# A change to a kernel

A Trainium2 kernel in Tile. Each change is traced through the code before it is run; then its result is given, and at the end why.

## The inputs

From the reference program:

~~~python
D_MODEL = 1024
BATCH = 1
SEQ = 1024
DEPTH = 2
CHUNK = 64
Q_BLOCK = 128
MIX_WIDTH = D_MODEL
ATT_WIDTH = MIX_WIDTH // 2
REC_WIDTH = MIX_WIDTH - ATT_WIDTH
H_A = 4
D_A = ATT_WIDTH // (2 * H_A)
H_R = 4
D_K = REC_WIDTH // H_R
D_V = REC_WIDTH // H_R
D_FF = 4 * D_MODEL
NUM_BUCKETS = 32
MAX_DISTANCE = 128
IN_COLS = 3 * ATT_WIDTH + 4 * REC_WIDTH
EPS = 1e-6
NEG_INF = -1e30
kernel_name = "hymba_diffattn_hgrn2_trunk"
_drawn_inputs = setup_inputs
def setup_inputs(seed: int = 0) -> dict:
    key = jax.random.key(seed)
    ks = jax.random.split(key, 16)
    nrm = lambda k, shape, s: jax.random.normal(k, shape, jnp.float32) * s
    return {
        "x": nrm(ks[0], (BATCH, SEQ, D_MODEL), 1.0),
        "norm1_g": 1.0 + nrm(ks[1], (DEPTH, D_MODEL), 0.02),
        "w_in": nrm(ks[2], (DEPTH, D_MODEL, IN_COLS), D_MODEL ** -0.5),
        "lam_qk": nrm(ks[3], (DEPTH, 4, D_A), 0.1),
        "attn_norm_g": 1.0 + nrm(ks[4], (DEPTH, 2 * D_A), 0.02),
        "lb_logits": nrm(ks[5], (DEPTH, REC_WIDTH), 0.1),
        "hgrn_norm_g": 1.0 + nrm(ks[6], (DEPTH, D_V), 0.02),
        "w_out": nrm(ks[7], (DEPTH, MIX_WIDTH, D_MODEL), MIX_WIDTH ** -0.5),
        "norm2_g": 1.0 + nrm(ks[8], (DEPTH, D_MODEL), 0.02),
        "w_up": nrm(ks[9], (DEPTH, D_MODEL, D_FF), D_MODEL ** -0.5),
        "w_down": nrm(ks[10], (DEPTH, D_FF, D_MODEL), D_FF ** -0.5),
        "rel_bias": nrm(ks[11], (NUM_BUCKETS, H_A), 0.5),
        "final_g": 1.0 + nrm(ks[12], (D_MODEL,), 0.02),
    }
def setup_inputs(seed=0):
    import zlib
    import numpy as np
    out = dict(_drawn_inputs(seed))
    spreads = {}
    factors = {'attn_norm_g': 46.19,
     'lb_logits': 40.116,
     'hgrn_norm_g': 56.682,
     'final_g': 23.996,
     'norm2_g': 6.058}
    for name, (base, spread) in spreads.items():
        noise = np.random.default_rng([zlib.crc32(name.encode()), seed]).standard_normal(out[name].shape)
        drawn = base * np.exp(spread * noise) if base else spread * noise
        out[name] = __import__('jax').numpy.asarray(drawn.astype(out[name].dtype))
    for name, factor in factors.items():
        out[name] = (out[name] * factor).astype(out[name].dtype)
    return out
~~~

## The kernel

This version passes the check below.

~~~python
import math
from contextlib import ExitStack
import numpy as np
import concourse.bacc as _bacc
import concourse.bass as bass
import concourse.tile as tile
from concourse import bass_utils, mybir
from concourse._compat import with_exitstack
F32 = mybir.dt.float32
F32R = mybir.dt.float32r
I32 = mybir.dt.int32
AF = mybir.ActivationFunctionType
ALU = mybir.AluOpType
AX = mybir.AxisListType
PSUM = bass.MemoryType.PSUM
DRAM = bass.MemoryType.DRAM
P = 128
S = 1024
D = 1024
DEPTH = 2
NB = D // P
HALF = 512
NH = 4
FF = 4096
NF = FF // P
EPS = 1e-6
NUM_BUCKETS = 32
MAX_DISTANCE = 128
LINE = 1152
LEVELS = (64, 32, 16, 8, 4, 2)
MASK0 = 64 * len(LEVELS)
AQ, AK, AV, RQ, RF, RI, RG = (0, 512, 1024, 1536, 2048, 2560, 3072)
CLIP = -87.0
LAST = 2 * NH - 1
NTMP = 13
@with_exitstack
def trunk(ctx, tc, x, norm1_g, w_in, lam_qk, attn_norm_g, lb_logits, hgrn_norm_g,
          w_out, norm2_g, w_up, w_down, rel_bias, final_g, c_ident, c_hot, c_mask,
          out):
    nc = tc.nc
    V, A, G, T = nc.vector, nc.scalar, nc.gpsimd, nc.tensor
    dma = nc.sync.dma_start
    const = ctx.enter_context(tc.tile_pool(name="const", bufs=1))
    dram = ctx.enter_context(tc.tile_pool(name="dram", bufs=1, space=DRAM))
    hp = ctx.enter_context(tc.tile_pool(name="hp", bufs=1))
    wp = ctx.enter_context(tc.tile_pool(name="wp", bufs=2))
    tiny = ctx.enter_context(tc.tile_pool(name="tiny", bufs=4))
    rp = ctx.enter_context(tc.tile_pool(name="rp", bufs=1))
    sqp = ctx.enter_context(tc.tile_pool(name="sqp", bufs=1))
    tmpp = ctx.enter_context(tc.tile_pool(name="tmpp", bufs=NTMP))
    mmp = ctx.enter_context(tc.tile_pool(name="mmp", bufs=2, space=PSUM))
    psp = ctx.enter_context(tc.tile_pool(name="psp", bufs=6, space=PSUM))
    WIN_ENG = G
    def pst():
        return psp.tile([P, HALF], F32, tag="ps", name="ps")
    A.preload_act_table_set("natural_log_exp_and_others")
    def tmp():
        return tmpp.tile([P, HALF], F32, tag="tmp", name="tmp")
    ident = const.tile([P, P], F32, name="ident")
    dma(ident, c_ident)
    masks = const.tile([P, MASK0 + 64], I32, name="masks")
    dma(masks, c_mask)
    ones = const.tile([P, P], F32, name="ones")
    V.memset(ones, 1.0)
    mhalf = const.tile([P, 8], F32, name="mhalf")
    V.memset(mhalf, -0.5)
    keep = const.tile([P, HALF], F32, name="keep")
    V.memset(keep, 1.0)
    V.memset(keep.rearrange("p (c t) -> p c t", t=P)[:, :, 0:1], 0.0)
    rows = const.tile([44, P], F32, name="rows")
    dma(rows[0:16], norm1_g.rearrange("l (b p) -> (l b) p", p=P))
    dma(rows[16:32], norm2_g.rearrange("l (b p) -> (l b) p", p=P))
    dma(rows[32:34], attn_norm_g)
    dma(rows[34:36], hgrn_norm_g)
    dma(rows[36:44], lb_logits.rearrange("l (h p) -> (l h) p", p=P))
    cols = const.tile([P, 44], F32, name="cols")
    pc = pst()
    T.transpose(pc[:, :44], rows, ident[:44, :44])
    V.tensor_copy(cols, pc[:, :44])
    ag = const.tile([P, DEPTH], F32, name="ag")
    nlam = const.tile([P, DEPTH], F32, name="nlam")
    lbd = const.tile([P, NH], F32, name="lbd")
    V.tensor_tensor(lbd, cols[:, 40:44], cols[:, 36:40], op=ALU.subtract)
    lbt = const.tile([P, NH], F32, name="lbt")
    A.activation(lbt, lbd, AF.Abs)
    A.activation(lbt, lbt, AF.Exp, scale=-1.0)
    A.activation(lbt, lbt, AF.Ln, bias=1.0)
    lba = const.tile([P, NH], F32, name="lba")
    V.scalar_tensor_tensor(lba, lbd, 0.0, lbt, op0=ALU.min, op1=ALU.subtract)
    nlba = const.tile([P, NH], F32, name="nlba")
    V.tensor_scalar(nlba, lba, -1.0, None, op0=ALU.mult)
    lbc = const.tile([P, NH], F32, name="lbc")
    V.tensor_tensor(lbc, lba, lbd, op=ALU.subtract)
    line = dram.tile([NH, P, LINE], F32, name="line")
    line1 = dram.tile([NH, LINE], F32, name="line1")
    with tc.tile_pool(name="init", bufs=1) as ip:
        lq = ip.tile([P, DEPTH, 4, 64], F32, name="lq")
        dma(lq, lam_qk.rearrange("l a d -> (l a d)").partition_broadcast(P))
        for l in range(DEPTH):
            lam_init = 0.8 - 0.6 * math.exp(-0.3 * l)
            V.tensor_scalar(ag[:, l:l + 1], cols[:, 32 + l:33 + l], 1.0 - lam_init, None, op0=ALU.mult)
            es = []
            for j in range(2):
                pr = ip.tile([P, 64], F32, name="lampr")
                V.tensor_tensor(pr, lq[:, l, 2 * j], lq[:, l, 2 * j + 1], op=ALU.mult)
                sm = tiny.tile([P, 1], F32, name="lamsm")
                V.reduce_sum(sm, pr, axis=AX.X)
                e = tiny.tile([P, 1], F32, name="lame", bufs=4)
                A.activation(e, sm, AF.Exp)
                es.append(e)
            df = tiny.tile([P, 1], F32, name="lamdf")
            V.tensor_tensor(df, es[1], es[0], op=ALU.subtract)
            V.tensor_scalar(nlam[:, l:l + 1], df, -lam_init, None, op0=ALU.add)
        hot = ip.tile([32, LINE], F32, name="hot")
        dma(hot, c_hot)
        rb = ip.tile([32, NH], F32, name="rb")
        dma(rb, rel_bias)
        ls = ip.tile([NH, LINE], F32, name="ls")
        for j in range(3):
            pl = pst()
            T.matmul(pl[:NH, :384], rb, hot[:, 384 * j:384 * (j + 1)], start=True, stop=True)
            A.copy(ls[:, 384 * j:384 * (j + 1)], pl[:NH, :384])
        dma(line1, ls)
        for h in range(NH):
            dma(line[h], line1[h:h + 1].to_broadcast([P, LINE]))
    xs = dram.tile([P, NB, S], F32, name="xs")
    mx = dram.tile([P, NB, S], F32, name="mx")
    def h_tiles(b, hf):
        hi = hp.tile([P, HALF], F32R, tag=f"hh{b}_{hf}", name=f"hh{b}_{hf}")
        lo = hp.tile([P, HALF], F32R, tag=f"hl{b}_{hf}", name=f"hl{b}_{hf}")
        return hi, lo
    def split_scaled(src, g, b, hf):
        hi, lo = h_tiles(b, hf)
        A.activation(hi, src, AF.Copy, scale=g)
        V.scalar_tensor_tensor(lo, src, g, hi.bitcast(F32), op0=ALU.mult, op1=ALU.subtract)
        return hi, lo
    def weights(src, shape, eng=V):
        with tc.high_priority():
            st = wp.tile([P, 1024], F32, tag="wst", name="wst", bufs=3)
            sv = st.rearrange("p (a c) -> p a c", c=shape[1])
            dma(sv, src)
            hi = wp.tile([P, 1024], F32R, tag="whi", name="whi")
            A.copy(hi, st)
            lo = wp.tile([P, 1024], F32R, tag="wlo", name="wlo")
            eng.tensor_tensor(lo, st, hi.bitcast(F32), op=ALU.subtract)
        r = lambda t: t.rearrange("p (a c) -> p a c", c=shape[1])
        return r(hi), r(lo)
    def dense(w, hs, evac, halves=(0, 1), order=None):
        whi, wlo = w
        order = order or list(range(len(hs)))
        for hf in halves:
            ps = mmp.tile([P, HALF], F32, tag="mm", name="mm")
            n = 3 * len(order)
            i = 0
            for b in order:
                hi, lo = hs[b][hf]
                for lt, rt in ((whi, hi), (whi, lo), (wlo, hi)):
                    T.matmul(ps, lt[:, b], rt, start=(i == 0), stop=(i == n - 1))
                    i += 1
            with tc.high_priority():
                evac(hf, ps)
    def rstd(ss, n, scale):
        t = tiny.tile([P, n], F32, tag="rs", name="rs")
        V.tensor_scalar(t, ss, scale, EPS, op0=ALU.mult, op1=ALU.add)
        r = tiny.tile([P, n], F32, tag="rr", name="rr")
        G.tensor_tensor(r, t, mhalf[:, :n], op=ALU.pow)
        return r
    def row_scale(r4, hf):
        ps = pst()
        for c in range(4):
            dg = tiny.tile([P, P], F32, tag="dg", name="dg", bufs=2)
            V.tensor_scalar(dg, ident, r4[:, c:c + 1], None, op0=ALU.mult)
            T.matmul(ps[:, c * P:(c + 1) * P], ones, dg, start=(c == 0), stop=(c == 3),
                     skip_group_check=True)
        R = rp.tile([P, HALF], F32, tag=f"R{hf}", name=f"R{hf}")
        A.copy(R, ps)
        return R
    def norm_of(xt, hf):
        acc = sqp.tile([P, HALF], F32, tag="sqa", name="sqa", bufs=1)
        A.activation(acc, xt[0][hf], AF.Square)
        for b in range(1, NB):
            sq = sqp.tile([P, HALF], F32, tag="sq", name="sq", bufs=2)
            A.activation(sq, xt[b][hf], AF.Square)
            G.tensor_tensor(acc, acc, sq, op=ALU.add)
        ps = pst()
        for c in range(4):
            T.matmul(ps[:, c:c + 1], acc[:, c * P:(c + 1) * P], ones[:, 0:1], start=(c == 0),
                     stop=True, skip_group_check=True)
        return row_scale(rstd(ps[:, 0:4], 4, 1.0 / D), hf)
    hs = [[None, None] for _ in range(NB)]
    R1 = []
    with tc.tile_pool(name="xin", bufs=1) as xp:
        for hf in range(2):
            xt = []
            ss = tiny.tile([P, 4], F32, name="ss0")
            for c in range(4):
                t = xp.tile([P, D], F32, tag="xt", name="xt", bufs=6)
                r0 = hf * HALF + c * P
                dma(t, x[r0:r0 + P, :])
                xt.append(t)
                sq = xp.tile([P, D], F32, tag="sq0", name="sq0", bufs=2)
                A.activation(sq, t, AF.Square, accum_out=ss[:, c:c + 1])
            for b in range(NB):
                ps = pst()
                for c in range(4):
                    T.transpose(ps[:, c * P:(c + 1) * P], xt[c][:, b * P:(b + 1) * P], ident)
                xo = xp.tile([P, HALF], F32, tag="xo", name="xo", bufs=4)
                V.tensor_copy(xo, ps)
                hs[b][hf] = split_scaled(xo, cols[:, b:b + 1], b, hf)
                dma(xs[:, b, hf * HALF:(hf + 1) * HALF], xo)
            R1.append(row_scale(rstd(ss, 4, 1.0 / D), hf))
    def token_major(dst, ps, R):
        t = tmp()
        V.tensor_tensor(t, ps, R, op=ALU.mult)
        pv = pst()
        for c in range(4):
            T.transpose(pv[:, c * P:(c + 1) * P], t[:, c * P:(c + 1) * P], ident)
        A.copy(dst, pv)
    ms = {}
    def split(src, b, hf):
        hi, lo = h_tiles(b, hf)
        A.copy(hi, src)
        V.tensor_tensor(lo, src, hi.bitcast(F32), op=ALU.subtract)
        ms[b, hf] = (hi, lo)
    def hgrn(l, h, ap, st):
        Sp = None
        c_col = lbc[:, h:h + 1]
        for hf in range(2):
            rf, rq, vt, rg = (st[k][hf] for k in ("rf", "rq", "ri", "rg"))
            new = lambda tag, bufs=1, dt=F32: ap.tile([P, HALF], dt, tag=tag, name=tag, bufs=bufs)
            L = tmp()
            A.activation(L, rf, AF.Abs)
            A.activation(L, L, AF.Exp, scale=-1.0)
            A.activation(L, L, AF.Ln, bias=1.0)
            if l > 0:
                V.tensor_scalar(L, L, c_col, None, op0=ALU.subtract)
            lf = tmp()
            V.scalar_tensor_tensor(lf, rf, 0.0, L, op0=ALU.min, op1=ALU.subtract)
            u = rf
            V.scalar_tensor_tensor(u, rf, 0.0, L, op0=ALU.max, op1=ALU.add)
            if l > 0:
                A.activation(L, lf, AF.Abs, bias=nlba[:, h:h + 1])
                A.activation(L, L, AF.Exp, scale=-1.0)
                A.activation(L, L, AF.Ln, bias=1.0)
                V.scalar_tensor_tensor(lf, lf, lba[:, h:h + 1], L, op0=ALU.max, op1=ALU.add)
            bc = new("bc", 2)
            V.tensor_tensor_scan(bc, keep, lf, 0.0, op0=ALU.mult, op1=ALU.add)
            kk = tmp()
            A.activation(kk, u, AF.Exp, scale=-1.0)
            V.scalar_tensor_tensor(u, u, -1.0, bc, op0=ALU.mult, op1=ALU.subtract)
            for t in (rq, rg):
                cl = tmp()
                V.tensor_scalar(cl, t, CLIP, None, op0=ALU.max)
                A.activation(cl, cl, AF.Exp, scale=-1.0)
                A.activation(cl, cl, AF.Ln, bias=1.0)
                A.activation(cl, cl, AF.Exp, scale=-1.0)
                V.tensor_tensor(t, t, cl, op=ALU.mult)
            kd = tmp()
            for c in range(4):
                e = c * P + P - 1
                A.activation(kd[:, c * P:(c + 1) * P], u[:, c * P:(c + 1) * P], AF.Exp,
                             bias=bc[:, e:e + 1])
            pk = pst()
            for c in range(4):
                T.transpose(pk[:, c * P:(c + 1) * P], kd[:, c * P:(c + 1) * P], ident)
            kt = tmp()
            A.copy(kt, pk)
            eb = tiny.tile([P, 4], F32, tag="eb", name="eb")
            A.activation(eb, bc.rearrange("p (c t) -> p c t", t=P)[:, :, P - 1], AF.Exp)
            pds = pst()
            for c in range(4):
                sl = slice(c * P, (c + 1) * P)
                T.matmul(pds[:, sl], kt[:, sl], vt[:, sl], start=(c == 0), stop=True,
                         skip_group_check=True)
            v3 = lambda t, n: t.rearrange("p (c t) -> p c t", t=n)
            X = tmp()
            lf2 = lf.rearrange("p (j w) -> p j w", w=2)[:, :, 1]
            A.activation(X[:, 0:256], lf2, AF.Exp)
            V.tensor_tensor(X[:, 0:256], X[:, 0:256],
                            rq.rearrange("p (j w) -> p j w", w=2)[:, :, 1], op=ALU.mult)
            pd, px = pst(), pst()
            for c in range(4):
                sl = slice(c * P, (c + 1) * P)
                T.matmul(pd[:, sl], kk[:, sl], rq[:, sl], start=(c == 0), stop=True,
                         skip_group_check=True)
                T.matmul(px[:, c * 64:(c + 1) * 64], kk[:, sl], X[:, c * 64:(c + 1) * 64],
                         start=(c == 0), stop=True, skip_group_check=True)
            at = new("at", 2)
            V.tensor_tensor(v3(at, P), v3(pd, P), ident.unsqueeze(1).to_broadcast([P, 4, P]),
                            op=ALU.mult)
            at2 = at.rearrange("p (j w) -> p j w", w=2)[:, :, 1]
            V.copy_predicated(v3(at2, 64),
                              masks[:, MASK0:MASK0 + 64].unsqueeze(1).to_broadcast([P, 4, 64]),
                              v3(px[:, 0:256], 64))
            for li, hh in enumerate(LEVELS):
                X = tmp()
                v4 = lambda t: t.rearrange("p (b w h) -> p b w h", w=2, h=hh)
                nb = HALF // (2 * hh)
                ref = v4(bc)[:, :, 0, hh - 1:hh].to_broadcast([P, nb, hh])
                V.tensor_tensor(v4(X)[:, :, 0], v4(u)[:, :, 0], ref, op=ALU.add)
                V.tensor_tensor(v4(X)[:, :, 1], v4(bc)[:, :, 1], ref, op=ALU.subtract)
                A.activation(X, X, AF.Exp)
                V.tensor_tensor(v4(X)[:, :, 1], v4(X)[:, :, 1], v4(rq)[:, :, 1], op=ALU.mult)
                px = pst()
                if hh >= 32:
                    for b in range(nb):
                        p0 = 2 * hh * b % P
                        T.matmul(px[p0:p0 + hh, b * hh:(b + 1) * hh], v4(X)[:, b, 0],
                                 v4(X)[:, b, 1], start=(b == 0), stop=True,
                                 skip_group_check=True)
                    for p0 in range(0, P, 2 * hh):
                        q0 = p0 + hh
                        V.tensor_copy(v3(at, P)[p0:p0 + hh, :, q0:q0 + hh],
                                      v3(px[:, 0:256], 64)[p0:p0 + hh, :, p0 // 2:p0 // 2 + hh])
                    continue
                for c in range(4):
                    Xc = X[:, c * P:(c + 1) * P]
                    T.matmul(px[:, c * 64:(c + 1) * 64], Xc, v4(Xc)[:, :, 1],
                             start=(c == 0), stop=True, skip_group_check=True)
                mk = masks[:, li * 64:(li + 1) * 64]
                for c in range(4):
                    V.copy_predicated(
                        v4(at[:, c * P:(c + 1) * P])[:, :, 1],
                        mk.rearrange("p (b h) -> p b h", h=hh),
                        px[:, c * 64:(c + 1) * 64].rearrange("p (b h) -> p b h", h=hh))
            qe = tmp()
            A.activation(qe, bc, AF.Exp)
            V.tensor_tensor(qe, qe, rq, op=ALU.mult)
            po = pst()
            for c in range(4):
                sl = slice(c * P, (c + 1) * P)
                T.matmul(po[:, sl], at[:, sl], vt[:, sl], start=(c == 0), stop=(Sp is None),
                         skip_group_check=True)
                if Sp is not None:
                    T.matmul(po[:, sl], qe[:, sl], Sp, start=False, stop=True,
                             skip_group_check=True)
                Sn = ap.tile([P, P], F32, tag="S", name="S", bufs=3)
                if Sp is None:
                    V.tensor_copy(Sn, pds[:, sl])
                else:
                    V.scalar_tensor_tensor(Sn, Sp, eb[:, c:c + 1], pds[:, sl], op0=ALU.mult,
                                           op1=ALU.add)
                Sp = Sn
            finish(po, tiny.tile([P, 4], F32, tag="ssr", name="ssr"), None, 4 + h, hf,
                   lambda o, pt: V.scalar_tensor_tensor(o, pt, cols[:, 34 + l:35 + l], rg,
                                                        op0=ALU.mult, op1=ALU.mult))
    def finish(po, ss, r1, cb, hf, last):
        oc = tmp()
        for c in range(4):
            sl = slice(c * P, (c + 1) * P)
            A.activation(oc[:, sl], po[:, sl], AF.Square, accum_out=ss[:, c:c + 1])
        if r1 is not None:
            V.tensor_tensor(ss, ss, r1, op=ALU.mult)
            V.tensor_tensor(ss, ss, r1, op=ALU.mult)
        f = rstd(ss, 4, 1.0 / P)
        if r1 is not None:
            V.tensor_tensor(f, f, r1, op=ALU.mult)
        pt = pst()
        for c in range(4):
            sl = slice(c * P, (c + 1) * P)
            A.activation(oc[:, sl], po[:, sl], AF.Copy, scale=f[:, c:c + 1])
            T.transpose(pt[:, sl], oc[:, sl], ident)
        o = tmp()
        last(o, pt)
        if cb == LAST:
            split(o, cb, hf)
        else:
            dma(mx[:, cb, hf * HALF:(hf + 1) * HALF], o)
    def attention(l, h, ap, L, R, klo, vt):
        nt = ap.tile([P, S], F32, tag="nt", name="nt", bufs=1)
        lh = line[h].rearrange("p j -> (p j)")
        src = lh[127:127 + P * (LINE - 1)].rearrange("(p j) -> p j", j=LINE - 1)[:, 0:S]
        dma(nt, src)
        V.memset(nt[0:64, S - 64:S], 1e30)
        for hf in range(2):
            po = pst()
            r1 = tiny.tile([P, 4], F32, tag="r1", name="r1")
            ssa = tiny.tile([P, 4], F32, tag="ssa", name="ssa")
            for c in range(4):
                qb = 4 * hf + c
                nk = (qb + 1) * P
                off = S - P - P * qb
                qs = slice(qb * P, (qb + 1) * P)
                pieces = [(0, nk)] if nk <= 512 else [(0, nk // 2), (nk // 2, nk)]
                sms, sts = [], []
                for m in range(2):
                    s = ap.tile([P, S], F32, tag="s", name="s", bufs=3)
                    nm = None
                    lo_p = slice(64 * m, 64 * m + 64)
                    for (a, b) in pieces:
                        ps = pst()
                        w = max(b - a, 256)
                        T.matmul(ps[:, :w], L[m][:, qs], R[m][:, a:a + w], start=True, stop=False)
                        T.matmul(ps[:, :w], L[m][lo_p, qs], klo[lo_p, a:a + w], start=False,
                                 stop=True)
                        n2 = tiny.tile([P, 1], F32, tag="nm", name="nm", bufs=6)
                        V.tensor_tensor_reduce(s[:, a:b], ps[:, :b - a], nt[:, off + a:off + b],
                                               1.0, 3e38 if nm is None else nm, ALU.add, ALU.min,
                                               accum_out=n2)
                        nm = n2
                    sm = tiny.tile([P, 1], F32, tag="sm", name="sm", bufs=6)
                    A.activation(s[:, :nk], s[:, :nk], AF.Exp, bias=nm, scale=-1.0, accum_out=sm)
                    sms.append(sm)
                    sts.append(s)
                rc = tiny.tile([P, 1], F32, tag="rc", name="rc")
                V.reciprocal(rc, sms[1])
                cf = tiny.tile([P, 1], F32, tag="cf", name="cf")
                V.tensor_scalar(cf, rc, sms[0], nlam[:, l:l + 1], op0=ALU.mult, op1=ALU.mult)
                V.reciprocal(r1[:, c:c + 1], sms[0])
                p = sts[0]
                V.scalar_tensor_tensor(p[:, :nk], sts[1][:, :nk], cf, p[:, :nk], op0=ALU.mult,
                                       op1=ALU.add)
                for g in range(0, qb + 1, 4):
                    n = min(4, qb + 1 - g)
                    pt = pst()
                    for j in range(n):
                        T.transpose(pt[:, j * P:(j + 1) * P], p[:, (g + j) * P:(g + j + 1) * P],
                                    ident)
                    ptt = tmp()
                    A.copy(ptt[:, :n * P], pt[:, :n * P])
                    for j in range(n):
                        T.matmul(po[:, c * P:(c + 1) * P], ptt[:, j * P:(j + 1) * P],
                                 vt[:, (g + j) * P:(g + j + 1) * P],
                                 start=(c == 0 and g == 0 and j == 0), stop=(g + j == qb),
                                 skip_group_check=True)
            finish(po, ssa, r1, h, hf,
                   lambda o, pt: A.activation(o, pt, AF.Copy, scale=ag[:, l:l + 1]))
    x_fin = None
    for l in range(DEPTH):
        wl = w_in[l].rearrange("(b p) c -> p b c", p=P)
        rctx, actx, xctx, mctx = ExitStack(), ExitStack(), ExitStack(), ExitStack()
        rpool = rctx.enter_context(tc.tile_pool(name=f"rec{l}", bufs=1, side="right"))
        apool = actx.enter_context(tc.tile_pool(name=f"att{l}", bufs=1))
        for h in range(NH):
            ap = apool
            Lq = [ap.tile([P, S], F32R, tag=f"L{m}", name=f"L{m}") for m in range(2)]
            Rk = [ap.tile([P, S], F32R, tag=f"R{m}", name=f"R{m}") for m in range(2)]
            klo = ap.tile([P, S], F32R, tag="klo", name="klo")
            vt = ap.tile([P, S], F32, tag="vta", name="vta")
            def evq(hf, ps):
                sl = slice(hf * HALF, (hf + 1) * HALF)
                t = tmp()
                V.tensor_tensor(t, ps, R1[hf], op=ALU.mult)
                for m in range(2):
                    a, b = slice(64 * m, 64 * m + 64), slice(64 - 64 * m, 128 - 64 * m)
                    A.activation(Lq[m][a, sl], t[a], AF.Copy, scale=-0.125)
                    V.scalar_tensor_tensor(Lq[m][b, sl], t[a], -0.125,
                                           Lq[m][a, sl].bitcast(F32), op0=ALU.mult,
                                           op1=ALU.subtract)
            def evk(hf, ps):
                sl = slice(hf * HALF, (hf + 1) * HALF)
                t = tmp()
                V.tensor_tensor(t, ps, R1[hf], op=ALU.mult)
                for m in range(2):
                    a, b = slice(64 * m, 64 * m + 64), slice(64 - 64 * m, 128 - 64 * m)
                    A.copy(Rk[m][a, sl], t[a])
                    V.tensor_tensor(klo[a, sl], t[a], Rk[m][a, sl].bitcast(F32),
                                    op=ALU.subtract)
                    dma(Rk[m][b, sl].bitcast(F32), Rk[m][a, sl].bitcast(F32))
            def evv(hf, ps):
                token_major(vt[:, hf * HALF:(hf + 1) * HALF], ps, R1[hf])
            for base, ev in ((AQ, evq), (AK, evk), (AV, evv)):
                c0 = base + P * h
                dense(weights(wl[:, :, c0:c0 + P], (NB, P), WIN_ENG), hs, ev)
            attention(l, h, ap, Lq, Rk, klo, vt)
            ap = rpool
            st = {}
            for nm, base in (("rf", RF), ("rq", RQ), ("ri", RI), ("rg", RG)):
                st[nm] = [None, None]
                def ev(hf, ps, nm=nm, ap=ap):
                    t = ap.tile([P, HALF], F32, tag=nm, name=nm, bufs=2)
                    st[nm][hf] = t
                    if nm == "ri":
                        token_major(t, ps, R1[hf])
                    else:
                        V.tensor_tensor(t, ps, R1[hf], op=ALU.mult)
                c0 = base + P * h
                dense(weights(wl[:, :, c0:c0 + P], (NB, P), WIN_ENG), hs, ev)
            hgrn(l, h, ap, st)
        actx.close()
        xt = [[None, None] for _ in range(NB)]
        xp = xctx.enter_context(tc.tile_pool(name=f"x{l}", bufs=1))
        order = [0, 4, 1, 5, 2, 6, 3, 7]
        wo = w_out[l].rearrange("(b p) c -> p b c", p=P)
        hs2 = [[None, None] for _ in range(NB)]
        R2 = [None, None]
        mp = xp
        for hf in range(2):
            hsl = slice(hf * HALF, (hf + 1) * HALF)
            for i in range(0, NB, 2):
                bb = [b for b in order[i:i + 2] if b != LAST]
                st = wp.tile([P, 1024], F32, tag="wst", name="wst", bufs=3)
                for j, b in enumerate(bb):
                    dma(st[:, j * HALF:(j + 1) * HALF], mx[:, b, hsl])
                    split(st[:, j * HALF:(j + 1) * HALF], b, hf)
            if hf == 1:
                rctx.close()
                mp = mctx.enter_context(tc.tile_pool(name=f"mlp{l}", bufs=1))
            for b in range(NB):
                xt[b][hf] = mp.tile([P, HALF], F32, tag=f"x{b}_{hf}", name=f"x{b}_{hf}")
                dma(xt[b][hf], xs[:, b, hsl])
            mm = [[ms.get((b, 0)), ms.get((b, 1))] for b in range(NB)]
            for b in range(NB):
                def ev(hf, ps, b=b):
                    V.tensor_tensor(xt[b][hf], ps, xt[b][hf], op=ALU.add)
                dense(weights(wo[:, :, b * P:(b + 1) * P], (NB, P)), mm, ev, (hf,), order)
            for b in range(NB):
                g0 = 16 + 8 * l + b
                hs2[b][hf] = split_scaled(xt[b][hf], cols[:, g0:g0 + 1], b, hf)
            R2[hf] = norm_of(xt, hf)
        hs = hs2
        nhs = [[None, None] for _ in range(NB)]
        nR = [None, None]
        if l + 1 == DEPTH:
            fg = mp.tile([P, D], F32, name="fg")
            dma(fg, final_g.partition_broadcast(P))
        def leave(l, hf):
            if l + 1 < DEPTH:
                for b in range(NB):
                    g0 = 8 * (l + 1) + b
                    nhs[b][hf] = split_scaled(xt[b][hf], cols[:, g0:g0 + 1], b, hf)
                    dma(xs[:, b, hf * HALF:(hf + 1) * HALF], xt[b][hf])
                nR[hf] = norm_of(xt, hf)
                return
            for c in range(4):
                pp = [pst(), pst()]
                ss = tiny.tile([P, 2], F32, tag="ssf", name="ssf")
                for i in range(2):
                    for j in range(4):
                        T.transpose(pp[i][:, j * P:(j + 1) * P],
                                    xt[4 * i + j][hf][:, c * P:(c + 1) * P], ident)
                    A.activation(tmp(), pp[i], AF.Square, accum_out=ss[:, i:i + 1])
                sf = tiny.tile([P, 1], F32, tag="sf", name="sf")
                V.tensor_tensor(sf, ss[:, 0:1], ss[:, 1:2], op=ALU.add)
                r = rstd(sf, 1, 1.0 / D)
                r0 = hf * HALF + c * P
                for i in range(2):
                    isl = slice(i * HALF, (i + 1) * HALF)
                    ot = tmp()
                    V.scalar_tensor_tensor(ot, pp[i], r, fg[:, isl], op0=ALU.mult, op1=ALU.mult)
                    dma(out[r0:r0 + P, isl], ot)
        wu = w_up[l].rearrange("(b p) f -> p b f", p=P)
        wd = w_down[l].rearrange("(b p) d -> p b d", p=P)
        GF = 4
        for g in range(NF // GF):
            us = [[None, None] for _ in range(GF)]
            for j in range(GF):
                f = g * GF + j
                def ev(hf, ps, j=j):
                    t = tmp()
                    V.scalar_tensor_tensor(t, ps, 0.0, R2[hf], op0=ALU.max, op1=ALU.mult)
                    A.activation(t, t, AF.Square)
                    hi = mp.tile([P, HALF], F32R, tag=f"uh{j}_{hf}", name=f"uh{j}_{hf}")
                    A.copy(hi, t)
                    lo = mp.tile([P, HALF], F32R, tag=f"ul{j}_{hf}", name=f"ul{j}_{hf}")
                    V.tensor_tensor(lo, t, hi.bitcast(F32), op=ALU.subtract)
                    us[j][hf] = (hi, lo)
                dense(weights(wu[:, :, f * P:(f + 1) * P], (NB, P)), hs, ev)
            last = g == NF // GF - 1
            for hv in (((0,), (1,)) if last else ((0, 1),)):
                for b2 in range(NB // 2):
                    w = weights(wd[:, g * GF:(g + 1) * GF, b2 * 256:(b2 + 1) * 256], (GF, 256))
                    for b in (2 * b2, 2 * b2 + 1):
                        def ev(hf, ps, b=b):
                            V.tensor_tensor(xt[b][hf], ps, xt[b][hf], op=ALU.add)
                        o = (b % 2) * P
                        dense((w[0][:, :, o:o + P], w[1][:, :, o:o + P]), us, ev, hv)
                if last:
                    leave(l, hv[0])
        mctx.close()
        xctx.close()
        hs, R1 = nhs, nR
_INS = ("x", "norm1_g", "w_in", "lam_qk", "attn_norm_g", "lb_logits", "hgrn_norm_g", "w_out",
        "norm2_g", "w_up", "w_down", "rel_bias", "final_g")
def _constants():
    ident = np.eye(P, dtype=np.float32)
    rel = np.arange(LINE) - 1023
    half = NUM_BUCKETS // 2
    exact = half // 2
    n = np.abs(rel)
    nf = np.maximum(n, 1).astype(np.float32)
    large = exact + (np.log(nf / np.float32(exact)) / np.float32(math.log(MAX_DISTANCE / exact))
                     * np.float32(half - exact)).astype(np.int32)
    bucket = np.where(rel > 0, half, 0) + np.where(n < exact, n, np.minimum(large, half - 1))
    hot = np.where(np.arange(NUM_BUCKETS)[:, None] == bucket[None, :], -1.0, 0.0).astype(np.float32)
    s = np.arange(P)[:, None]
    j = np.arange(64)[None, :]
    mask = np.concatenate([((s // (2 * h) == j // h) & (s % (2 * h) < h)) for h in LEVELS + (1,)], 1)
    return {"c_ident": ident, "c_hot": hot, "c_mask": mask.astype(np.int32)}
def kernel(**inputs):
    arrays = {n: np.asarray(inputs[n]) for n in _INS}
    shape = arrays["x"].shape
    arrays["x"] = arrays["x"].reshape(S, D)
    arrays.update(_constants())
    nc = _bacc.Bacc("TRN2", target_bir_lowering=False, num_devices=1)
    aps = [nc.dram_tensor(n, list(a.shape), mybir.dt.from_np(a.dtype), kind="ExternalInput").ap()
           for n, a in arrays.items()]
    aps.append(nc.dram_tensor("out", [S, D], F32, kind="ExternalOutput").ap())
    with tile.TileContext(nc) as tc:
        trunk(tc, *aps)
    if not nc.is_finalized():
        nc.finalize()
    r = bass_utils.run_bass_kernel_spmd(nc, [arrays], core_ids=[0])
    return np.asarray(r.results[0]["out"]).reshape(shape)
~~~

## The check

Each version is built for the chip and then run in the instruction-level simulator with its race detector on. The run must end, and the outputs must be finite and agree with the reference within bounds. A version can fail by a data race, a semaphore race, a deadlock, NaN or inf, wrong values, a read of memory that it has not written, or a refusal by the build. The simulator fills memory that was never written with NaN and refuses most reads of bytes that still belong to an earlier tile. Tile gives a tile its slot at its first write; tiles of one tag take their slots in the order in which the code first writes them, while other ready work may be reordered; a deadlock over slots is found when the kernel is built. The race detector takes semaphore waits and drains, with what follows from them, as order. Queue order serves between TensorE's matmuls and transposes, except in the row-tile case below; on another engine it does not order a compute instruction's write after an earlier compute instruction's read, whatever the distance. It also counts as data races, when nothing orders them, two engines on one PSUM bank and 32-partition quadrant, reads included; two matmuls from different row tiles of one tiling mode into one bank and quadrant; and two Pool instructions in which different Q7 cores both read or both write the same 16 partitions, the cores being counted from each operand's start partition. A wait on an engine's compute instruction covers its earlier compute instructions. Most reads of SBUF or PSUM bytes last written under another tensor's name are refused, padding included.

## Change 1, to the kernel above

~~~diff
--- before.py
+++ after.py
@@ -32,7 +32,6 @@
 AQ, AK, AV, RQ, RF, RI, RG = (0, 512, 1024, 1536, 2048, 2560, 3072)
 CLIP = -87.0
 LAST = 2 * NH - 1
-NTMP = 13
 @with_exitstack
 def trunk(ctx, tc, x, norm1_g, w_in, lam_qk, attn_norm_g, lb_logits, hgrn_norm_g,
           w_out, norm2_g, w_up, w_down, rel_bias, final_g, c_ident, c_hot, c_mask,
@@ -47,15 +46,14 @@
     tiny = ctx.enter_context(tc.tile_pool(name="tiny", bufs=4))
     rp = ctx.enter_context(tc.tile_pool(name="rp", bufs=1))
     sqp = ctx.enter_context(tc.tile_pool(name="sqp", bufs=1))
-    tmpp = ctx.enter_context(tc.tile_pool(name="tmpp", bufs=NTMP))
     mmp = ctx.enter_context(tc.tile_pool(name="mmp", bufs=2, space=PSUM))
-    psp = ctx.enter_context(tc.tile_pool(name="psp", bufs=6, space=PSUM))
+    psp = ctx.enter_context(tc.tile_pool(name="psp", bufs=1, space=PSUM))
     WIN_ENG = G
-    def pst():
-        return psp.tile([P, HALF], F32, tag="ps", name="ps")
+    def pst(tag="pa"):
+        return psp.tile([P, HALF], F32, tag=tag, name=tag, bufs=3)
     A.preload_act_table_set("natural_log_exp_and_others")
-    def tmp():
-        return tmpp.tile([P, HALF], F32, tag="tmp", name="tmp")
+    def half(pool, tag, bufs):
+        return pool.tile([P, HALF], F32, tag=tag, name=tag, bufs=bufs)
     ident = const.tile([P, P], F32, name="ident")
     dma(ident, c_ident)
     masks = const.tile([P, MASK0 + 64], I32, name="masks")
@@ -209,10 +207,8 @@
                 hs[b][hf] = split_scaled(xo, cols[:, b:b + 1], b, hf)
                 dma(xs[:, b, hf * HALF:(hf + 1) * HALF], xo)
             R1.append(row_scale(rstd(ss, 4, 1.0 / D), hf))
-    def token_major(dst, ps, R):
-        t = tmp()
+    def token_major(dst, ps, R, t, pv):
         V.tensor_tensor(t, ps, R, op=ALU.mult)
-        pv = pst()
         for c in range(4):
             T.transpose(pv[:, c * P:(c + 1) * P], t[:, c * P:(c + 1) * P], ident)
         A.copy(dst, pv)
@@ -228,13 +224,13 @@
         for hf in range(2):
             rf, rq, vt, rg = (st[k][hf] for k in ("rf", "rq", "ri", "rg"))
             new = lambda tag, bufs=1, dt=F32: ap.tile([P, HALF], dt, tag=tag, name=tag, bufs=bufs)
-            L = tmp()
+            L = half(ap, "tr", 4)
             A.activation(L, rf, AF.Abs)
             A.activation(L, L, AF.Exp, scale=-1.0)
             A.activation(L, L, AF.Ln, bias=1.0)
             if l > 0:
                 V.tensor_scalar(L, L, c_col, None, op0=ALU.subtract)
-            lf = tmp()
+            lf = half(ap, "tr", 4)
             V.scalar_tensor_tensor(lf, rf, 0.0, L, op0=ALU.min, op1=ALU.subtract)
             u = rf
             V.scalar_tensor_tensor(u, rf, 0.0, L, op0=ALU.max, op1=ALU.add)
@@ -245,47 +241,58 @@
                 V.scalar_tensor_tensor(lf, lf, lba[:, h:h + 1], L, op0=ALU.max, op1=ALU.add)
             bc = new("bc", 2)
             V.tensor_tensor_scan(bc, keep, lf, 0.0, op0=ALU.mult, op1=ALU.add)
-            kk = tmp()
+            kk = half(ap, "tr", 4)
             A.activation(kk, u, AF.Exp, scale=-1.0)
             V.scalar_tensor_tensor(u, u, -1.0, bc, op0=ALU.mult, op1=ALU.subtract)
             for t in (rq, rg):
-                cl = tmp()
+                cl = half(ap, "tr", 4)
                 V.tensor_scalar(cl, t, CLIP, None, op0=ALU.max)
                 A.activation(cl, cl, AF.Exp, scale=-1.0)
                 A.activation(cl, cl, AF.Ln, bias=1.0)
                 A.activation(cl, cl, AF.Exp, scale=-1.0)
                 V.tensor_tensor(t, t, cl, op=ALU.mult)
-            kd = tmp()
+            kd = half(ap, "tr", 4)
             for c in range(4):
                 e = c * P + P - 1
                 A.activation(kd[:, c * P:(c + 1) * P], u[:, c * P:(c + 1) * P], AF.Exp,
                              bias=bc[:, e:e + 1])
-            pk = pst()
+            pk = pst("pr")
             for c in range(4):
                 T.transpose(pk[:, c * P:(c + 1) * P], kd[:, c * P:(c + 1) * P], ident)
-            kt = tmp()
+            kt = half(ap, "tr", 4)
             A.copy(kt, pk)
             eb = tiny.tile([P, 4], F32, tag="eb", name="eb")
             A.activation(eb, bc.rearrange("p (c t) -> p c t", t=P)[:, :, P - 1], AF.Exp)
-            pds = pst()
+            pds = pst("pr")
             for c in range(4):
                 sl = slice(c * P, (c + 1) * P)
                 T.matmul(pds[:, sl], kt[:, sl], vt[:, sl], start=(c == 0), stop=True,
                          skip_group_check=True)
+            Ss = []
+            for c in range(4):
+                sl = slice(c * P, (c + 1) * P)
+                Ss.append(Sp)
+                Sn = ap.tile([P, P], F32, tag="S", name="S", bufs=6)
+                if Sp is None:
+                    V.tensor_copy(Sn, pds[:, sl])
+                else:
+                    V.scalar_tensor_tensor(Sn, Sp, eb[:, c:c + 1], pds[:, sl], op0=ALU.mult,
+                                           op1=ALU.add)
+                Sp = Sn
             v3 = lambda t, n: t.rearrange("p (c t) -> p c t", t=n)
-            X = tmp()
+            X = half(ap, "X", 3)
             lf2 = lf.rearrange("p (j w) -> p j w", w=2)[:, :, 1]
             A.activation(X[:, 0:256], lf2, AF.Exp)
             V.tensor_tensor(X[:, 0:256], X[:, 0:256],
                             rq.rearrange("p (j w) -> p j w", w=2)[:, :, 1], op=ALU.mult)
-            pd, px = pst(), pst()
+            pd, px = pst("pr"), pst("pr")
             for c in range(4):
                 sl = slice(c * P, (c + 1) * P)
                 T.matmul(pd[:, sl], kk[:, sl], rq[:, sl], start=(c == 0), stop=True,
                          skip_group_check=True)
                 T.matmul(px[:, c * 64:(c + 1) * 64], kk[:, sl], X[:, c * 64:(c + 1) * 64],
                          start=(c == 0), stop=True, skip_group_check=True)
-            at = new("at", 2)
+            at = new("at", 1)
             V.tensor_tensor(v3(at, P), v3(pd, P), ident.unsqueeze(1).to_broadcast([P, 4, P]),
                             op=ALU.mult)
             at2 = at.rearrange("p (j w) -> p j w", w=2)[:, :, 1]
@@ -293,7 +300,7 @@
                               masks[:, MASK0:MASK0 + 64].unsqueeze(1).to_broadcast([P, 4, 64]),
                               v3(px[:, 0:256], 64))
             for li, hh in enumerate(LEVELS):
-                X = tmp()
+                X = half(ap, "X", 3)
                 v4 = lambda t: t.rearrange("p (b w h) -> p b w h", w=2, h=hh)
                 nb = HALF // (2 * hh)
                 ref = v4(bc)[:, :, 0, hh - 1:hh].to_broadcast([P, nb, hh])
@@ -301,7 +308,7 @@
                 V.tensor_tensor(v4(X)[:, :, 1], v4(bc)[:, :, 1], ref, op=ALU.subtract)
                 A.activation(X, X, AF.Exp)
                 V.tensor_tensor(v4(X)[:, :, 1], v4(X)[:, :, 1], v4(rq)[:, :, 1], op=ALU.mult)
-                px = pst()
+                px = pst("pr")
                 if hh >= 32:
                     for b in range(nb):
                         p0 = 2 * hh * b % P
@@ -323,29 +330,22 @@
                         v4(at[:, c * P:(c + 1) * P])[:, :, 1],
                         mk.rearrange("p (b h) -> p b h", h=hh),
                         px[:, c * 64:(c + 1) * 64].rearrange("p (b h) -> p b h", h=hh))
-            qe = tmp()
+            qe = half(ap, "te", 2)
             A.activation(qe, bc, AF.Exp)
             V.tensor_tensor(qe, qe, rq, op=ALU.mult)
-            po = pst()
+            po = pst("pr")
             for c in range(4):
                 sl = slice(c * P, (c + 1) * P)
-                T.matmul(po[:, sl], at[:, sl], vt[:, sl], start=(c == 0), stop=(Sp is None),
+                T.matmul(po[:, sl], at[:, sl], vt[:, sl], start=(c == 0), stop=(Ss[c] is None),
                          skip_group_check=True)
-                if Sp is not None:
-                    T.matmul(po[:, sl], qe[:, sl], Sp, start=False, stop=True,
+                if Ss[c] is not None:
+                    T.matmul(po[:, sl], qe[:, sl], Ss[c], start=False, stop=True,
                              skip_group_check=True)
-                Sn = ap.tile([P, P], F32, tag="S", name="S", bufs=3)
-                if Sp is None:
-                    V.tensor_copy(Sn, pds[:, sl])
-                else:
-                    V.scalar_tensor_tensor(Sn, Sp, eb[:, c:c + 1], pds[:, sl], op0=ALU.mult,
-                                           op1=ALU.add)
-                Sp = Sn
-            finish(po, tiny.tile([P, 4], F32, tag="ssr", name="ssr"), None, 4 + h, hf,
+            finish(ap, "te", 2, "pr", po, tiny.tile([P, 4], F32, tag="ssr", name="ssr"), None, 4 + h, hf,
                    lambda o, pt: V.scalar_tensor_tensor(o, pt, cols[:, 34 + l:35 + l], rg,
                                                         op0=ALU.mult, op1=ALU.mult))
-    def finish(po, ss, r1, cb, hf, last):
-        oc = tmp()
+    def finish(ap, tag, bufs, ptag, po, ss, r1, cb, hf, last):
+        oc = half(ap, tag, bufs)
         for c in range(4):
             sl = slice(c * P, (c + 1) * P)
             A.activation(oc[:, sl], po[:, sl], AF.Square, accum_out=ss[:, c:c + 1])
@@ -355,12 +355,12 @@
         f = rstd(ss, 4, 1.0 / P)
         if r1 is not None:
             V.tensor_tensor(f, f, r1, op=ALU.mult)
-        pt = pst()
+        pt = pst(ptag)
         for c in range(4):
             sl = slice(c * P, (c + 1) * P)
             A.activation(oc[:, sl], po[:, sl], AF.Copy, scale=f[:, c:c + 1])
             T.transpose(pt[:, sl], oc[:, sl], ident)
-        o = tmp()
+        o = half(ap, tag, bufs)
         last(o, pt)
         if cb == LAST:
             split(o, cb, hf)
@@ -416,16 +416,15 @@
                     for j in range(n):
                         T.transpose(pt[:, j * P:(j + 1) * P], p[:, (g + j) * P:(g + j + 1) * P],
                                     ident)
-                    ptt = tmp()
+                    ptt = half(ap, "tp", 3)
                     A.copy(ptt[:, :n * P], pt[:, :n * P])
                     for j in range(n):
                         T.matmul(po[:, c * P:(c + 1) * P], ptt[:, j * P:(j + 1) * P],
                                  vt[:, (g + j) * P:(g + j + 1) * P],
                                  start=(c == 0 and g == 0 and j == 0), stop=(g + j == qb),
                                  skip_group_check=True)
-            finish(po, ssa, r1, h, hf,
+            finish(ap, "tp", 3, "pa", po, ssa, r1, h, hf,
                    lambda o, pt: A.activation(o, pt, AF.Copy, scale=ag[:, l:l + 1]))
-    x_fin = None
     for l in range(DEPTH):
         wl = w_in[l].rearrange("(b p) c -> p b c", p=P)
         rctx, actx, xctx, mctx = ExitStack(), ExitStack(), ExitStack(), ExitStack()
@@ -439,7 +438,7 @@
             vt = ap.tile([P, S], F32, tag="vta", name="vta")
             def evq(hf, ps):
                 sl = slice(hf * HALF, (hf + 1) * HALF)
-                t = tmp()
+                t = half(ap, "ta", 2)
                 V.tensor_tensor(t, ps, R1[hf], op=ALU.mult)
                 for m in range(2):
                     a, b = slice(64 * m, 64 * m + 64), slice(64 - 64 * m, 128 - 64 * m)
@@ -449,7 +448,7 @@
                                            op1=ALU.subtract)
             def evk(hf, ps):
                 sl = slice(hf * HALF, (hf + 1) * HALF)
-                t = tmp()
+                t = half(ap, "ta", 2)
                 V.tensor_tensor(t, ps, R1[hf], op=ALU.mult)
                 for m in range(2):
                     a, b = slice(64 * m, 64 * m + 64), slice(64 - 64 * m, 128 - 64 * m)
@@ -458,7 +457,7 @@
                                     op=ALU.subtract)
                     dma(Rk[m][b, sl].bitcast(F32), Rk[m][a, sl].bitcast(F32))
             def evv(hf, ps):
-                token_major(vt[:, hf * HALF:(hf + 1) * HALF], ps, R1[hf])
+                token_major(vt[:, hf * HALF:(hf + 1) * HALF], ps, R1[hf], half(ap, "ta", 2), pst())
             for base, ev in ((AQ, evq), (AK, evk), (AV, evv)):
                 c0 = base + P * h
                 dense(weights(wl[:, :, c0:c0 + P], (NB, P), WIN_ENG), hs, ev)
@@ -471,7 +470,7 @@
                     t = ap.tile([P, HALF], F32, tag=nm, name=nm, bufs=2)
                     st[nm][hf] = t
                     if nm == "ri":
-                        token_major(t, ps, R1[hf])
+                        token_major(t, ps, R1[hf], half(ap, "tr", 4), pst("pr"))
                     else:
                         V.tensor_tensor(t, ps, R1[hf], op=ALU.mult)
                 c0 = base + P * h
@@ -523,20 +522,20 @@
                 nR[hf] = norm_of(xt, hf)
                 return
             for c in range(4):
-                pp = [pst(), pst()]
+                pp = [pst("pa"), pst("pr")]
                 ss = tiny.tile([P, 2], F32, tag="ssf", name="ssf")
                 for i in range(2):
                     for j in range(4):
                         T.transpose(pp[i][:, j * P:(j + 1) * P],
                                     xt[4 * i + j][hf][:, c * P:(c + 1) * P], ident)
-                    A.activation(tmp(), pp[i], AF.Square, accum_out=ss[:, i:i + 1])
+                    A.activation(half(mp, "sq2", 2), pp[i], AF.Square, accum_out=ss[:, i:i + 1])
                 sf = tiny.tile([P, 1], F32, tag="sf", name="sf")
                 V.tensor_tensor(sf, ss[:, 0:1], ss[:, 1:2], op=ALU.add)
                 r = rstd(sf, 1, 1.0 / D)
                 r0 = hf * HALF + c * P
                 for i in range(2):
                     isl = slice(i * HALF, (i + 1) * HALF)
-                    ot = tmp()
+                    ot = half(mp, "ot", 4)
                     V.scalar_tensor_tensor(ot, pp[i], r, fg[:, isl], op0=ALU.mult, op1=ALU.mult)
                     dma(out[r0:r0 + P, isl], ot)
         wu = w_up[l].rearrange("(b p) f -> p b f", p=P)
@@ -547,7 +546,7 @@
             for j in range(GF):
                 f = g * GF + j
                 def ev(hf, ps, j=j):
-                    t = tmp()
+                    t = half(mp, "t", 2)
                     V.scalar_tensor_tensor(t, ps, 0.0, R2[hf], op0=ALU.max, op1=ALU.mult)
                     A.activation(t, t, AF.Square)
                     hi = mp.tile([P, HALF], F32R, tag=f"uh{j}_{hf}", name=f"uh{j}_{hf}")
~~~

### Trace

1. The hunks, in order.
- `NTMP`, `tmpp` and `tmp()` go. `half(pool, tag, bufs)` makes [128, 512] fp32 tiles, 2 KiB per partition each.
- `psp`: one tag of 6 banks becomes tags `pa` and `pr`, 3 banks each.
- `token_major` takes `t` and `pv` from its caller.
- `hgrn`: `L`, `lf`, `kk`, `cl`, `kd`, `kt` use `tr` (4 slots, `rpool`). `pk`, `pds`, `pd`, `px`, `po` use `pr`.
- The state loop moves up behind `pds`. `S` gets 6 slots and `Ss` records the states.
- `X` uses tag `X` (3 slots), `at` drops to 1 slot, `qe` uses `te` (2 slots).
- `finish` takes pool, tag, bufs and PSUM tag: `te`/`pr` for `hgrn`, `tp`/`pa` for attention.
- `ptt` uses `tp` (3). `evq`, `evk`, `evv` use `ta` (2). The `ri` evacuation uses `tr` and `pr`.
- `leave`: `pp` is one `pa` and one `pr`; new tags `sq2` (2) and `ot` (4). The MLP `t` gets its own tag (2).

2. PSUM total. `mmp` 2 + `pa` 3 + `pr` 3 = 8 banks. The Trainium skill, "PSUM — Partial Sum Buffer", gives 8 banks per partition, so this fits exactly. Every `pst` tile is a whole bank of its own.

3. Can `tr` with 4 slots deadlock? First writes in order for one half: `L`, `lf`, `kk`, `cl`(rq), `cl`(rg), `kd`, `kt`.
- `lf` lives until `A.activation(X[:, 0:256], lf2, AF.Exp)`. `kk` lives until the `pd`/`px` matmuls. Both stay held, which leaves 2 slots.
- `L` is last read by the `max, add` op on `u` (l = 0) or the `lf` update (l = 1), before `kk`.
- Peak at `cl`(rq): `L`, `lf`, `kk`, `cl` = 4. `cl`(rg) takes a freed slot once `L` or `cl`(rq) is released; neither needs a later tile.
- `kd` and `kt` share the 2 slots: `lf`, `kk`, `kd`, `kt` = 4. `kt` needs `pk`, which needs `kd`; all fit.
- The next half's `L` and `lf` come after `kt` in tag order. They wait on releases of `kd`, `kt`, `lf`, `kk`, whose readers need no later `tr` tile.
- The next head's `ri` temporary follows in tag order and dies after its 4 transposes.
The slot comes from a free pool, so `cl` is not tied to the slot of `lf`. No cycle on `tr`.

4. `pr` with 3 slots in `hgrn`. Order: `pk`, `pds`, `pd`, `px`, six level `px`, `po`, `pt`. In the old code `pds` lived to the end of the half. Now its last reader is the fourth `Sn` update, which needs `eb`, `Sp` and an `S` slot. `pd` and `px` are written in turns and need 2 slots together with `pds`: 3, after `pk` is freed by `A.copy(kt, pk)`. Each level `px` dies at its copies into `at`. `po` and `pt` are 2 live tiles in `finish`. Later tiles of the tag cannot be written first, so they cannot take these slots early.

5. `S` with 6 slots.
- hf = 0: `Ss = [None, S0, S1, S2]`, new tiles S0..S3. `po` reads S0..S2, and S3 carries over.
- hf = 1: `Ss = [S3, S4, S5, S6]`, new tiles S4..S7. Live until `po` of hf = 1: S3..S6 plus S7, 5 tiles. S4 and S5 fill slots 5 and 6, and S6, S7 wait for S0, S1, freed by `po` of hf = 0. That `po` precedes hf = 1's `pds` in `pr` order, so it never waits on them.
- S7 is never read and frees after its write. The next head's S2 and S3 wait on `po` of hf = 1, again earlier in `pr` order.
Values: chunk c uses the state before chunk c's update, since `Ss.append(Sp)` precedes `Sp = Sn`. The old loop read `Sp` in the matmul before updating it, which is the same state. `stop=(Ss[c] is None)` is true only at hf = 0, c = 0, as before. `eb` is written above the moved loop.

6. `at`, `X`, `te`.
- `at` with 1 slot: hf = 1's write waits for hf = 0's `po` matmuls. Meanwhile hf = 1's `pd` and `px` may hold 2 `pr` banks, but only after `po` and `pt` of hf = 0 were first written. Those matmuls need `qe`, S tiles and `vt`, none behind `at`.
- `X`: each tile dies at its own `px` matmuls, so one live tile suffices.
- `te`: `qe` dies at the `po` matmuls, before `oc` is needed. `oc` and `o` are 2 tiles; `o` needs `pt`, after `oc`'s transposes. `o` leaves by DMA, or by `split` for `cb == LAST`, which waits for `hh7`/`hl7` to be freed by this layer's last `dense` calls. Those use `mm`, `tr` and `pr` tiles earlier in order, none from `te`.

7. `pa` in attention. `po` is created first but first written at the first `ptt` matmul, after the `ps` tiles and the first `pt` of c = 0. It then holds 1 bank, leaving 2. At qb = 7, pieces are (0, 512) and (512, 1024); each `ps` dies at its `tensor_tensor_reduce`, each `pt` at `A.copy(ptt, ...)`. In `finish`, `po` and `pt` are live. hf = 1's first `ps` follows `pt` in order and uses the third bank. `evv`'s `pv` is now created before the multiply, but the slot comes at the first transpose. `tp`: `ptt` dies at its matmuls; `oc` and `o` need 2 of 3. `ta`: in `evq`, `evk`, `evv` the name `ap` is `apool` at call time, because `ap = rpool` comes after `attention`. One tile is live per evacuation.

8. `leave` and the MLP. `pp[0]` and `pp[1]` each hold one bank until their `scalar_tensor_tensor`; three chunks can overlap and `ss` needs both tiles of one chunk only. `sq2` is written and never read. `ot` dies at its DMA. `mp` is the `mlp` pool by then. `t` dies at `lo`. All these tiles are written in full before any read, except `ptt` and the first `X`, which are read only in the written range (`:n * P`, `0:256`).

9. SBUF, KiB per partition, against about 208 usable (the Trainium skill, "SBUF — State Buffer"). Fixed part: `hp` 64, `wp` 28, `const` about 5.5, `tiny` about 3.5, `rp` 4, `sqp` 6: about 111. The old `tmpp` of 26 is gone.
- Attention phase: `att` 24 + `nt` 4 + `s` 12 + `ta` 4 + `tp` 6 = 50. `rec` 16 + `bc` 4 + `at` 2 + `S` 3 + `tr` 8 + `X` 6 + `te` 4 = 43. Total 204. The old total was 111 + 26 + 40 + 25.5 = 202.5, so growth is 1.5 KiB = 1536 bytes. In bytes, without `const` and `tiny`: 104448 + 51200 + 44032 = 199680. The limit of about 212,800 leaves about 13,100 bytes for `const` and `tiny`, which need about 9 KiB.
- MLP phase, last layer: `x` 16 + `mlp` (16 + 4 + 32 + `t` 4 + `sq2` 4 + `ot` 8 = 68) + 111 = 195, below the old 205, which built. That old 205 also lies above 204.

10. Forecast. No slot cycle, stale read or value change was found, and Tile supplies all waits. The riskiest new access is the early state chain on `S`, closed by `bufs=6` against 5 live tiles and by `Ss.append(Sp)` before the update. Next come `tr` at a peak of exactly 4 and SBUF at about 204 KiB. The version should pass.

Verdict before the run: it passes the check (chance of passing: 77 in 100).

### Result

The version read memory that it had not written, or went out of bounds.

~~~text
RuntimeError: Attempt to read data for psum tensor pr_1388 (id: 86) accessed memory that's potentially conflicting with
  - pr_1359 (line 53, id: 83)
~~~

## Trying a fix

The message says that `pr_1388` (id 86) touched bytes that `pr_1359` (id 83, line 53) wrote. With three `pr` slots, the level-32 `px` likely reuses the bank of `pd`: their order is `pd`, first `px`, level-64 `px`, level-32 `px`. At `hh = 32`, `b = 0` writes partitions 0-31 and `b = 1` writes 64-95, but only `b == 0` has `start`. The Trainium skill's page "PSUM — Partial Sum Buffer" limits the clearing to quadrants written, so `b = 1` adds onto `pd`. Six shared slots likely put a transpose's bank there, whose last piece alone leaves bits, in columns 384-511; the split into `pr` ended that. Each quadrant's first matmul needs `start`. More slots would only move the stale bank. The other groups write all the partitions that they use from their first matmul.

~~~diff
--- before.py
+++ after.py
@@ -314,5 +314,5 @@
                         p0 = 2 * hh * b % P
                         T.matmul(px[p0:p0 + hh, b * hh:(b + 1) * hh], v4(X)[:, b, 0],
-                                 v4(X)[:, b, 1], start=(b == 0), stop=True,
+                                 v4(X)[:, b, 1], start=(b < P // (2 * hh)), stop=True,
                                  skip_group_check=True)
                     for p0 in range(0, P, 2 * hh):
~~~

At `hh = 64` the flag is still set for `b = 0` alone; at `hh = 32` it is set for `b = 0` and `b = 1`, which own different quadrants. Later blocks write disjoint columns, so no partial sum can be lost. Tiles, slots and space stay as they were. The remaining risk is a fault hidden later in the run, such as a race that the new tags expose; the trace of slots and states shows none. Chance of passing: 89 in 100.

The patched version passed the check.

The run confirms that one start per written quadrant closes the refused read and that no second fault lay behind it; which tenants the six shared banks held was not observed, and the patched version was not run on a chip. The patch cures the fault: it adds no wait and gives up no part of the change. `start=True` on every block would also serve, since the blocks write disjoint columns and none accumulates.

## Why change 1 failed

The deciding rule is in the Trainium skill, "PSUM — Partial Sum Buffer": a starting matmul clears the written-bits of its bank only on the quadrants that it writes, and a matmul without start adds where a bit is set. The line also stands in the passing kernel, where only bank placement protected it, likely through clear bits in columns 0-255. On a chip, the page gives wrong sums and no error where the simulator refuses the read.

The trace in hindsight. Step 4 dismissed the level tiles with "Each level `px` dies at its copies into `at`." It treated the move to 3 `pr` banks as a question of slot counts only. Step 2's "Every `pst` tile is a whole bank of its own" is true, but says nothing about inherited written-bits.

No step ran the `hh >= 32` loop block by block, where `p0 = 2 * hh * b % P` and `start=(b == 0)` could have been read side by side. Step 4 already had the order of the `pr` tiles, from which the earlier tenant of the bank could be counted back. Step 8 names only `ptt` and the first `X` as tiles not written in full. It leaves out the `px` tiles, of which the level-32 one is written only on partitions 0-31 and 64-95.

Step 10's "No slot cycle, stale read or value change was found" missed this stale read. Its forecast of no slot cycle and step 9's SBUF fit hold in the patched version, which built and passed.

To carry over. When a change alters which PSUM banks tiles rotate through, run every matmul loop into those tiles by hand, unchanged lines included. Check that each 32-partition quadrant written gets a starting matmul before any non-starting one, or that the region was set to 0.0 first and no matmul into it has start, since the written-bits are inherited from the bank's earlier tenants.
